# Four layers of attention, gated recurrence, convolution and routed experts

A Trainium2 kernel in raw Bass, and a series of changes to it. Each change is traced through the code, then its result is given.

The kernel runs `DEPTH` = 4 layers over 256 tokens, held as two chunks of 128: attention in layers 0 and 3, `hgrn` in layer 1, a convolution in layer 2, each followed by a router and experts. Weight units are loaded into slots, each with its own `unit_in` semaphore. PE fills PSUM banks, and ScalarE and VectorE drain them into regions of a few large SBUF buffers whose bytes are reused from phase to phase. `plan` lists the fills ahead of time and gives each one a bank, a number on `bank_filled`, a drainer and a count on `drained_by`; `free` makes PE wait until the earlier user of a bank has been drained. All ordering between engines comes from such hand-written semaphore waits.

## The inputs

The reference program's inputs, by name, type and shape:

~~~text
x: float32 [1, 256, 1024]
ln_mix_g: float32 [4, 1024]
ln_mix_b: float32 [4, 1024]
ln_ffn_g: float32 [4, 1024]
ln_ffn_b: float32 [4, 1024]
fox_w_in: float32 [2, 1024, 3088]
fox_b_f: float32 [2, 16]
fox_w_out: float32 [2, 1024, 1024]
hgrn_w_in: float32 [1, 1024, 4096]
hgrn_lb_logits: float32 [4, 1024]
hgrn_norm_g: float32 [1, 128]
hgrn_w_out: float32 [1, 1024, 1024]
conv_w_in: float32 [1, 1024, 3072]
conv_w: float32 [1, 3, 1024]
conv_w_out: float32 [1, 1024, 1024]
moe_w_group: float32 [4, 1024, 4]
moe_b_group: float32 [4, 4]
moe_w_expert: float32 [4, 1024, 32]
moe_b_expert: float32 [4, 32]
moe_w_gate: float32 [4, 32, 1024, 256]
moe_w_up: float32 [4, 32, 1024, 256]
moe_w_down: float32 [4, 32, 256, 1024]
~~~

## The kernel

This version passes the check below. Parts that the changes do not touch are left out, as marked.

~~~python
import math
from contextlib import ExitStack
import numpy as np
import concourse.bass as bass
from concourse import mybir
F32 = mybir.dt.float32
I32 = mybir.dt.int32
ACT = mybir.ActivationFunctionType
ALU = mybir.AluOpType
AX = mybir.AxisListType.X
P = 128
D = 1024
KD = D // P
T = 256
TC = T // P
DEPTH = 4
HEADS, HD = 16, 64
HH, HK = 8, 128
CW = 3
NG, EG = 4, 8
NE = NG * EG
ED = 256
FC = ED // P
HB = 512
NH = D // HB
LN_EPS, RMS_EPS = 1e-5, 1e-6
ALPHA = float((2 * DEPTH) ** 0.25)
BIG = 1e30
QE = 4
W = P // QE
NQ = NE // QE
NW = T // W
GU = 4
QU = GU + FC
UNIT = 4096
RING = 6
EARLY = 3
SLOTS = RING + EARLY
PARTS = 4
WINDOW_LIMIT = W
MORE = (NW - 1) * NQ
FREE = 1
KINDS = [layer % 3 for layer in range(DEPTH)]
IN_UNITS = {0: 6, 1: 8, 2: 6}
WEIGHTS_FIRST = {0: range(4), 1: (2, 3), 2: range(6)}
HGRN_ORDER = [2, 3, 0, 1, 4, 5, 6, 7]
MIX_UNITS = {k: n + NH for k, n in IN_UNITS.items()}
MIX_AT = [sum(MIX_UNITS[KINDS[i]] + NQ * QU for i in range(l)) for l in range(DEPTH)]
MOE_AT = [MIX_AT[l] + MIX_UNITS[KINDS[l]] for l in range(DEPTH)]
PACKED = MOE_AT[-1] + NQ * QU
# ... lines 51 to 54 left out
    def put(unit, slot):
        held[slot] += 1
        at[unit], nth[unit] = slot, held[slot]
# ... lines 58 to 66 left out
SLOT_OF, NTH = slot_plan()
LEVELS = [64, 32, 16, 8, 4, 2, 1]
NL = len(LEVELS) + 1
DIRECT = 3
NM = NL - DIRECT
# ... lines 72 to 97 left out
CONST, CONST_AT = constants()
EARLY_AT = 6160
O_AT = EARLY_AT + UNIT
# ... lines 101 to 105 left out
    def add(self, key, bank, drainer):
        self.no[key] = len(self.no) + 1
        self.bank[key], self.drainer[key] = bank, drainer
        self.of[drainer] += 1
        self.count[key] = self.of[drainer]
        self.before[key] = self.user.get(bank)
        self.user[bank] = key
    def mark(self, name, banks):
        self.before[name] = [self.user[b] for b in banks if b in self.user]
def plan():
    f = Fills()
    turn = [0]
    def rot(n, base=0):
        turn[0] += 1
        return base + turn[0] % n
# ... lines 121 to 125 left out
    for l in range(DEPTH):
# ... lines 127 to 134 left out
            for h in range(NH):
                for c in range(TC):
                    f.add(("v", l, h, c), rot(8), "A")
            for h in range(HEADS + 3):
                if h < HEADS:
                    f.add(("S", l, h), rot(8), "V")
                if 2 <= h < HEADS + 2:
                    f.add(("PT", l, h - 2), rot(8), "A")
                if h >= 3:
                    f.add(("O", l, h - 3), rot(8), "V")
        elif kind == 1:
            for h in range(NH):
                f.add(("lb", l, h), rot(8), "A")
                f.add(("omlb", l, h), rot(8), "A")
            for h in range(NH):
                for c in range(TC):
                    f.add(("fg", l, h, c), rot(8), "A")
            for m in range(4):
                f.add(("q", l, m), rot(8), "A")
            for c in range(TC):
                for half in range(2):
                    f.add(("kT", l, c, half), rot(8), "A")
            for name in "ig":
                for h in range(NH):
                    for c in range(TC):
                        f.add((name, l, h, c), rot(8), "A")
            for h in range(HH + 2):
                if h < HH:
                    for c in range(TC):
                        for b in range(2):
# ... lines 165 to 188 left out
FILLS = plan()
def build(nc, a, out):
    with ExitStack() as ctx:
        def sb(name, shape, dt=F32):
            return ctx.enter_context(nc.sbuf_tensor(name, shape, dt))
        def sem(name):
            return ctx.enter_context(nc.semaphore(name))
# ... lines 196 to 207 left out
        psum = ctx.enter_context(nc.psum_tensor("psum", [P, 8, HB], F32))
        def table(name):
            return const[:, CONST_AT[name][0]:CONST_AT[name][1]]
# ... lines 211 to 215 left out
        def region(t, at, shape):
            n = int(np.prod(shape))
            v = t[:, at:at + n]
            if len(shape) == 1:
                return v
            names = "abcd"[:len(shape)]
            spec = f"p ({' '.join(names)}) -> p {' '.join(names)}"
            return v.rearrange(spec, **{k: s for k, s in zip(names[:-1], shape[:-1])})
# ... lines 224 to 234 left out
        pT = region(extra, 1152, [2, 384])
        psums = region(extra, 1920, [HEADS, TC])
        nmax = region(extra, 1952, [3, TC])
        rsum = region(extra, 1958, [2, TC])
        oT = region(work, 0, [KD, T])
        affine = region(work, EARLY_AT, [2, D])
        qT = region(work, 0, [HH, T])
        kT = region(work, 2048, [HH, T])
        fg = region(work, 4096, [TC, D])
        i_sb = region(work, 6144, [TC, D])
        sg_sb = region(work, 8192, [TC, D])
        lbs = region(work, O_AT, [2, D])
        lb_diag = region(work, 6144, [2, KD, P])
        qk = region(extra, 0, [2, TC, NL, P])
        masked = region(extra, 4096, [NM, P])
        scT = region(extra, 5120, [2, 3, P])
        square = region(extra, 5888, [TC, P])
        norm_g = region(small, 384, [HK])
        ssq = region(small, 336, [TC, HH])
        ssq_t = region(small, 352, [TC, HH])
        rms = region(small, 368, [TC, HH])
        bT = region(work, 0, [KD, T])
        PADT = T + CW - 1
        zT = region(work, 2048, [KD, PADT])
        yT = region(work, 2048 + KD * PADT, [KD, T])
# ... lines 260 to 280 left out
        m2 = region(small, 164, [TC, NG])
        dge = region(small, 208, [TC, NG + 1])
        ege = region(small, 218, [TC, NG + 1])
        gsum = region(small, 228, [TC])
        den = region(small, 230, [TC])
        w1 = region(small, 232, [TC])
        w2 = region(small, 234, [TC])
        cmax = region(small, 236, [1])
        lb_in_sb = region(small, 240, [DEPTH, KD])
        lb_e = region(small, 272, [DEPTH, KD])
        lb_m = region(small, 304, [KD])
        lb_s = region(small, 312, [KD])
        lb_v = region(small, 320, [2, KD])
        picked = region(work, 5120, [TC, NE])
        gates = region(work, 5184, [TC, NE])
        rank = region(work, 5248, [TC, NE])
        a1 = region(work, 5312, [TC, NE])
        a2 = region(work, 5376, [TC, NE])
        le = region(work, 5440, [TC, NE])
        ranks = region(work, 5504, [TC, NE])
        const_in, b_in, w_r_in, wf_in, taps_in, lb_in, cum_in, norm_in = (
            sem(n) for n in ("const_in", "b_in", "w_r_in", "wf_in", "taps_in", "lb_in", "cum_in", "norm_in"))
        x_in = [sem(f"x_in{c}") for c in range(TC)]
        affine_in, last_in, tables_in = sem("affine_in"), sem("last_in"), sem("tables_in")
        unit_in = [sem(f"unit_in{s}") for s in range(SLOTS)]
# ... lines 306 to 324 left out
        MOE = ("sel_ready", "gathered", "xw_ready", "silu_ready", "h_ready", "hT_filled", "hT_ready",
# ... lines 326 to 331 left out
        def spare(sems):
            return FREE if sems is more else 0
        def filled(key):
            return bank_filled, FILLS.no[key]
        def drained(key):
            return drained_by[FILLS.drainer[key]], FILLS.count[key]
        def bank(key, n=HB, at=0):
            return psum[:, FILLS.bank[key], at:at + n]
        def landed(*unit):
            return unit_in[SLOT_OF[unit]], 16 * NTH[unit]
# ... lines 342 to 344 left out
        def moe_used(l, v):
            return unit_used, NQ * QU * l + v + 1
# ... lines 347 to 354 left out
        def more_path(eng, l, runs, body):
            eng.wait_ge(most_ready, l + 1)
            over = eng.value_load(most[0:1, l:l + 1], min_val=0, max_val=1)
            with eng.If(over > 0):
                body(l, runs)
            return over + runs
# ... lines 361 to 394 left out
            def experts(l):
                for v in range(NQ * QU):
                    if v < SLOTS:
                        slot_freed(l, v)
                    else:
                        sp.wait_ge(*moe_used(l, v - SLOTS))
                    load(MOE_AT[l] + v, "moe", l, v)
            def load_quad(l, q, u, to, into):
                sp.dma_start(to, a["units"][bass.ds(q * QU + (MOE_AT[l] + u), 1)].rearrange("n p c -> p (n c)")).then_inc(into, 16)
# ... lines 404 to 425 left out
        def _(pool):
            def small_loads():
                pool.dma_start(lb_in_sb, a["hgrn_lb_logits"].rearrange("r (p k) -> p r k", k=KD)).then_inc(lb_in, 16)
                pool.dma_start(b_router[:, :, 0:NG], a["moe_b_group"].partition_broadcast(P)).then_inc(b_in, 16)
                pool.dma_start(b_router[:, :, NG:], a["moe_b_expert"].partition_broadcast(P)).then_inc(b_in, 16)
                pool.dma_start(norm_g, a["hgrn_norm_g"][0].partition_broadcast(P)).then_inc(norm_in, 16)
                for w in range(CW):
                    pool.dma_start(taps[:, w, :], a["conv_w"][0, w].rearrange("(k p) -> p k", p=P),
                                   allow_slow_non_contiguous=True).then_inc(taps_in, 16)
            def load_last_affine():
                l = DEPTH - 1
                pool.wait_ge(*moe_used(l, [v for v in range(NQ * QU) if SLOT_OF["moe", l, v] == RING][-1]))
                for g, name in enumerate(("ln_ffn_g", "ln_ffn_b")):
                    pool.dma_start(affine[:, g, :], a[name][l].partition_broadcast(P)).then_inc(last_in, 16)
            pool.dma_start(affine_t[:].rearrange("p j g k -> p (j g k)"), a["affine"]).then_inc(affine_in, 16)
            for l in range(DEPTH):
                kind, j = KINDS[l], KINDS[:l].count(KINDS[l])
                if kind == 0:
                    if l:
                        pool.wait_ge(x_ready[1], 4 * l - 2)
                    pool.dma_start(wf, a["fox_w_f"][j].rearrange("(k p) c -> p k c", p=P)).then_inc(wf_in, 16)
                    pool.dma_start(bf, a["fox_b_f"][j].partition_broadcast(P)).then_inc(wf_in, 16)
                if l == 0:
                    pool.wait_ge(part_in[-1], 16)
                    small_loads()
                if l:
                    pool.wait_ge(*filled(("logits", l - 1)))
                pool.dma_start(w_router[:, :, 0:NG], a["moe_w_group"][l].rearrange("(k p) c -> p k c", p=P)).then_inc(w_r_in, 16)
                pool.dma_start(w_router[:, :, NG:], a["moe_w_expert"][l].rearrange("(k p) c -> p k c", p=P)).then_inc(w_r_in, 16)
                if l:
                    pool.wait_ge(x_ready[1], 4 * l)
                if kind == 0:
                    nc.gpsimd.memset(qa[64:66, :, :], 1.0).then_inc(ones_set, 1)
                    pool.wait_ge(*drained(("f", l)))
                    nc.gpsimd.memset(ka[64:66, :, :], 1.0).then_inc(ones_set, 1)
                    pool.wait_ge(ones_set, 2 * (j + 1))
                    pool.wait_ge(*drained(("cum", l)))
                    pool.dma_start(qa[65:66, :, :], cum[0:HEADS, 0:1, :]).then_inc(cum_in, 16)
                    pool.dma_start(ka[64:65, :, :], cum[0:HEADS, 1:2, :]).then_inc(cum_in, 16)
                elif kind == 1:
                    for h in range(HH):
                        pool.wait_ge(*drained(("E", l, h, TC - 1, 1)))
                        for i, m in enumerate(LEVELS):
                            e = qk[:, h % 2, :, i, :].rearrange("p c (b s m) -> p c b s m", s=2, m=m)[:, :, :, 0, :]
# ... lines 470 to 477 left out
        def _(pe):
            for s in (first["hT_filled"], more["hT_filled"], more["unit_used"], more["combined"]):
                pe.sem_inc(s, FREE)
            pe.wait_ge(const_in, 16)
            def free(key):
                before = FILLS.before[key]
                for b in before if isinstance(before, list) else [before] if before else []:
                    pe.wait_ge(*drained(b))
            def keep_busy(n, bank_no):
                for _ in range(n):
                    nc.tensor.matmul(psum[:, bank_no, :], ident, const[:, 0:HB], start=True, stop=True)
            def transposes(key, parts):
                free(key)
                for i, t in enumerate(parts):
                    last = nc.tensor.transpose(bank(key, P, i * P), t, ident)
                last.then_inc(bank_filled, 1)
            def x_transposes(j, chunks=range(TC)):
                for c in chunks:
                    if j < 0:
                        pe.wait_ge(x_in[c], 16)
                    for half in range(2):
                        if j >= 0:
                            pe.wait_ge(x_ready[c], 2 * j + half + 1)
                        transposes(("xT", j, c, half), [x[:, c, (4 * half + i) * P:(4 * half + i + 1) * P] for i in range(4)])
# ... lines 502 to 505 left out
            def weights_unit(l, n, name, m0):
                pe.wait_ge(*landed("mix", l, n))
                w = slot("mix", l, n).rearrange("p (s k c) -> p s k c", s=HB // P, k=KD)
                for m in range(2):
                    key = (name, l, m0 + m)
                    free(key)
                    for s in range(2):
                        if (l, n) == (0, 0) and 2 * m + s:
                            pe.wait_ge(part_in[2 * m + s - 1], 16)
                        for k in range(KD):
                            if (n, m, s) == (0, 0, 0):
                                for c in range(TC):
                                    wait_xT(2 * l - 1, c, k)
                            last = nc.tensor.matmul(bank(key, T, s * T), w[:, 2 * m + s, k, :], xT[:, k, :],
                                                    start=(k == 0), stop=(k == KD - 1))
                    last.then_inc(bank_filled, 1)
            def tokens_unit(l, n, name, h):
                pe.wait_ge(*landed("mix", l, n))
                w = slot("mix", l, n).rearrange("p (k c) -> p k c", k=KD)
                for c in range(TC):
                    key = (name, l, h, c)
                    free(key)
                    for k in range(KD):
                        if n == 0:
                            wait_xT(2 * l - 1, c, k)
                        last = nc.tensor.matmul(bank(key), xT[:, k, c * P:(c + 1) * P], w[:, k, :],
                                                start=(k == 0), stop=(k == KD - 1))
                    last.then_inc(bank_filled, 1)
            def residual(chunks=range(TC)):
                for c in chunks:
                    for k in range(KD):
                        nc.tensor.matmul(psum[:, 4 + NH * c + k // 4, k % 4 * P:(k % 4 + 1) * P], xT[:, k, c * P:(c + 1) * P], alpha_i,
                                         start=(k % 4 == 0), stop=False, skip_group_check=True)
            def output_projection(l, lhs):
                for h in range(NH):
                    n = IN_UNITS[KINDS[l]] + h
                    pe.wait_ge(*landed("mix", l, n))
                    w = slot("mix", l, n).rearrange("p (k c) -> p k c", k=KD)
                    for c in range(TC):
                        for k in range(KD):
                            last = nc.tensor.matmul(psum[:, 4 + NH * c + h, :], lhs[:, k, c * P:(c + 1) * P], w[:, k, :],
                                                    start=False, stop=(k == KD - 1), skip_group_check=True)
                        if h == NH - 1:
                            last.then_inc(z_ready, 1)
                    if h == 0:
                        last.then_inc(half_ready, 1)
# ... lines 552 to 557 left out
            def attention(l, j):
# ... lines 559 to 576 left out
                nc.tensor.matmul(psum[0:HEADS, FILLS.bank[key], P:T], lf[:, 1, :], tri,
                                 start=False, stop=True).then_inc(bank_filled, 1)
                for m in range(2):
                    tokens_unit(l, 4 + m, "v", m)
                pe.wait_ge(*drained(("q", l, 3)))
                pe.wait_ge(*drained(("k", l, 3)))
                pe.wait_ge(*drained(("v", l, 1, 1)))
                pe.wait_ge(cum_in, 32 * (j + 1))
                for h in range(HEADS + 3):
                    if h < HEADS:
# ... lines 587 to 589 left out
                        nc.tensor.matmul(bank(key, T, P), qa[0:66, h, P:T], ka[0:66, h, :],
                                         start=True, stop=True).then_inc(bank_filled, 1)
                    if 2 <= h < HEADS + 2:
                        g = h - 2
# ... lines 594 to 596 left out
                        for i in range(3):
                            last = nc.tensor.transpose(bank(key, P, i * P), sm[:, g % 3, i * P:(i + 1) * P], ident)
                        last.then_inc(bank_filled, 1)
                    if h >= 3:
                        g = h - 3
                        key = ("O", l, g)
                        free(key)
                        pe.wait_ge(*drained(("PT", l, g)))
                        pair = slice((g // 2) * P, (g // 2 + 1) * P)
                        nc.tensor.matmul(bank(key, P), pT[:, g % 2, 0:P], v_sb[:, 0, pair], start=True, stop=True)
                        nc.tensor.matmul(bank(key, P, P), pT[:, g % 2, P:T], v_sb[:, 0, pair], start=True, stop=False)
                        nc.tensor.matmul(bank(key, P, P), pT[:, g % 2, T:3 * P], v_sb[:, 1, pair],
                                         start=False, stop=True).then_inc(bank_filled, 1)
                o_transposes(l, lambda c: drained(("O", l, HEADS - 1)))
                free(("z banks", l))
                residual()
                pe.wait_ge(*drained(("oT", l, 1, 0)))
                pe.wait_ge(*drained(("oT", l, 1, 1)))
                output_projection(l, oT)
            def hgrn(l):
                pe.wait_ge(diag_ready, 2)
                flat = lb_diag.rearrange("p s m k -> p s (m k)")
                for h in range(NH):
                    for s, name in enumerate(("lb", "omlb")):
                        free((name, l, h))
                        nc.tensor.matmul(bank((name, l, h)), ones, flat[:, s, h * HB:(h + 1) * HB],
                                         start=True, stop=True).then_inc(bank_filled, 1)
                for m in range(2):
                    tokens_unit(l, m, "fg", m)
                for m in range(2):
                    weights_unit(l, 2 + m, "q", 2 * m)
                for c in range(TC):
                    for half in range(2):
                        pe.wait_ge(fg_ready, TC * half + c + 1)
                        transposes(("kT", l, c, half),
                                   [fg[:, c, (4 * half + i) * P:(4 * half + i + 1) * P] for i in range(4)])
                for m in range(2):
                    tokens_unit(l, 4 + m, "i", m)
                for m in range(2):
                    tokens_unit(l, 6 + m, "g", m)
                pe.wait_ge(*drained(("q", l, 3)))
                pe.wait_ge(log_ready, 4)
                pe.wait_ge(*drained(("i", l, 1, 1)))
                for h in range(HH + 2):
                    if h < HH:
                        for c in range(TC):
                            for b in range(2):
# ... lines 644 to 648 left out
                                else:
                                    nc.tensor.matmul(bank(key, 3 * P), lfh, spans[:, HB:HB + 3 * P], start=True, stop=True)
                                    last = nc.tensor.matmul(bank(key, P, 3 * P), lfh, tri, start=True, stop=True)
                                last.then_inc(bank_filled, 1)
                    if 1 <= h <= HH:
                        g = h - 1
# ... lines 655 to 658 left out
                        nc.tensor.matmul(bank(key, P), qk[:, g % 2, 0, NL - 1, :], qk[:, g % 2, 1, NL - 1, :],
                                         start=True, stop=True).then_inc(bank_filled, 1)
                        for c in range(TC):
                            key = ("sc", l, g, c)
# ... lines 663 to 697 left out
            def convolution(l):
                for i, name in enumerate("bch"):
                    for m in range(2):
                        weights_unit(l, 2 * i + m, name, 2 * m)
                free(("z banks", l))
                residual()
                pe.wait_ge(y_conv, 4)
                output_projection(l, yT)
# ... lines 706 to 779 left out
            def experts(l):
                gather(first, l * NQ, 0, 0)
                gather(first, l * NQ, 0, 1, 2)
                for q in range(NQ):
                    units = [("moe", l, q * QU + u) for u in range(QU)]
                    quad(first, l * NQ + q, q % 2, [(slot(*u), landed(*u)) for u in units], q < NQ - 1, q == NQ - 1)
# ... lines 786 to 790 left out
                        gather(more, n, 0, 1)
                        quad(more, n, 0, [(ring[:, u, :], (more_in[u], n * 16 + 16)) for u in range(QU)], False, True)
            x_transposes(-1)
            runs = 0
            for l in range(DEPTH):
                if KINDS[l] == 0:
                    attention(l, KINDS[:l].count(0))
                elif KINDS[l] == 1:
                    hgrn(l)
                else:
                    convolution(l)
                pe.wait_ge(w_r_in, 32 * (l + 1))
                x_transposes(2 * l, [0])
                free(("xT", 2 * l, 1, 0))
                keep_busy(1, FILLS.bank["xT", 2 * l, 1, 0])
                x_transposes(2 * l, [1])
                free(("logits", l))
                for c in range(TC):
                    for k in range(KD):
                        wait_xT(2 * l, c, k)
                        last = nc.tensor.matmul(bank(("logits", l), NG + NE, c * 64), xT[:, k, c * P:(c + 1) * P],
                                                w_router[:, k, :], start=(k == 0), stop=(k == KD - 1))
                last.then_inc(bank_filled, 1)
                residual()
                key = ("rank", l)
                free(key)
                pe.wait_ge(picked_ready, l + 1)
                nc.tensor.matmul(bank(key, NE), strict, picked[:, 0, :], start=True, stop=True)
                nc.tensor.matmul(bank(key, 2 * NE, NE), ones, picked[:, 0, :].unsqueeze(1).to_broadcast([P, 2, NE]),
                                 start=True, stop=False)
                nc.tensor.matmul(bank(key, NE, NE), strict, picked[:, 1, :], start=False, stop=False)
                nc.tensor.matmul(bank(key, NE, 2 * NE), ones, picked[:, 1, :], start=False, stop=True).then_inc(bank_filled, 1)
                keep_busy(1, FILLS.bank["logits", l])
                free(("moe banks", l))
                experts(l)
                runs = more_path(pe, l, runs, experts_more)
                if l < DEPTH - 1:
                    free(("xT", 2 * l + 1, 0, 0))
                    keep_busy(3, FILLS.bank["xT", 2 * l + 1, 0, 0])
                    x_transposes(2 * l + 1)
        @block.scalar
        def _(act):
            steps = [0]
            def step(ins):
                steps[0] += 1
                ins.then_inc(act_step, 1)
                act.wait_ge(act_step, steps[0])
            def drain(key, dst, src, func=ACT.Copy, **kw):
                act.wait_ge(*filled(key))
                nc.scalar.activation(dst, src, func, **kw).then_inc(drained_by["A"], 1)
            def scaled(j, k, dst, src):
                return nc.scalar.activation(dst, src, ACT.Identity, scale=affine_t[:, j, 0, k:k + 1], bias=affine_t[:, j, 1, k:k + 1])
            def x_drains(j):
                for half in range(2):
                    key = ("xT", j, 0, half)
                    if j < 0:
                        drain(key, xT[:, 4 * half:4 * half + 4, 0:P], bank(key).rearrange("p (k t) -> p k t", k=4))
                        continue
                    act.wait_ge(*filled(key))
                    for i in range(4):
                        ins = scaled(j, 4 * half + i, xT[:, 4 * half + i, 0:P], bank(key, P, i * P))
                    ins.then_inc(drained_by["A"], 1)
            def o_drains(l):
                for c in range(TC):
                    key = ("oT", l, c, 0)
                    drain(key, oT[:, 0:4, c * P:(c + 1) * P], bank(key).rearrange("p (k t) -> p k t", k=4))
            def inverse_roots(of, mid, to, ready, n, done, **kw):
                act.wait_ge(ready, n)
                step(nc.scalar.activation(mid, of, ACT.Ln, **kw))
                nc.scalar.activation(to, mid, ACT.Exp, scale=-0.5).then_inc(done, 1)
            def norm(j):
                def normalised(c):
                    act.wait_ge(nmr_ready, j + 1)
                    for h in range(NH):
                        nc.scalar.activation(x[:, c, h * HB:(h + 1) * HB], psum[:, 4 + NH * c + h, :], ACT.Identity,
# ... lines 866 to 872 left out
            def attention(l, j):
                act.wait_ge(lfz_ready, j + 1)
                step(nc.scalar.activation(lf_t, lf_z, ACT.Abs))
                step(nc.scalar.activation(lf_t, lf_t, ACT.Exp, scale=-1.0))
                nc.scalar.preload_act_table_set("natural_log")
                nc.scalar.activation(lf_t, lf_t, ACT.Ln, bias=1.0).then_inc(lfe_ready, 1)
                nc.scalar.preload_act_table_set("natural_log_exp_and_others")
                for m in range(4):
                    key = ("q", l, m)
                    act.wait_ge(*filled(key))
                    for s in range(2):
                        ins = nc.scalar.activation(qa[0:HD, 4 * m + s:4 * m + s + 3:2, :],
                                                   psum[HD * s:HD * (s + 1), FILLS.bank[key], :].rearrange("p (m t) -> p m t", m=2),
                                                   ACT.Copy, scale=HD ** -0.5)
                    ins.then_inc(drained_by["A"], 1)
                if l == 0:
                    act.wait_ge(lbx_ready, 1)
                    nc.scalar.activation(lb_e, lb_e, ACT.Exp).then_inc(lbe_ready, 1)
                for h in range(NH):
                    for c in range(TC):
                        drain(("v", l, h, c), v_sb[:, c, h * HB:(h + 1) * HB], bank(("v", l, h, c)))
                for h in range(HEADS + 2):
                    if h >= 2:
                        drain(("PT", l, h - 2), pT[:, h % 2, :], bank(("PT", l, h - 2), 3 * P))
                    if h < HEADS:
                        act.wait_ge(nmax_ready, j * HEADS + h + 1)
                        for c in range(TC):
                            cols = slice(0, P) if c == 0 else slice(P, 3 * P)
                            e = sm[:, h % 3, cols]
                            ins = nc.scalar.activation(e, e, ACT.Exp, scale=-1.0,
                                                       bias=nmax[:, h % 3, c:c + 1], accum_out=psums[:, h, c:c + 1])
                        ins.then_inc(p_ready, 1)
                o_drains(l)
            def hgrn(l):
                for h in range(NH):
                    for s, name in enumerate(("lb", "omlb")):
                        drain((name, l, h), lbs[:, s, h * HB:(h + 1) * HB], bank((name, l, h)))
                for h in range(NH):
                    for c in range(TC):
                        drain(("fg", l, h, c), fg[:, c, h * HB:(h + 1) * HB], bank(("fg", l, h, c)), ACT.Sigmoid)
                nc.scalar.preload_act_table_set("natural_log")
                for m in range(4):
                    drain(("q", l, m), qT[:, 2 * m:2 * m + 2, :], bank(("q", l, m)).rearrange("p (m t) -> p m t", m=2))
                for c in range(TC):
                    for half in range(2):
                        key = ("kT", l, c, half)
                        drain(key, kT[:, 4 * half:4 * half + 4, c * P:(c + 1) * P],
                              bank(key).rearrange("p (k t) -> p k t", k=4), ACT.Copy, scale=-1.0, bias=1.0)
                        f = fg[:, c, half * HB:(half + 1) * HB]
                        nc.scalar.activation(f, f, ACT.Ln).then_inc(log_ready, 1)
                for name, to, func in (("i", i_sb, ACT.Copy), ("g", sg_sb, ACT.Silu)):
                    for h in range(NH):
                        for c in range(TC):
                            drain((name, l, h, c), to[:, c, h * HB:(h + 1) * HB], bank((name, l, h, c)), func)
                nc.scalar.preload_act_table_set("natural_log_exp_and_others")
                for h in range(HH + 2):
                    if h < HH:
                        for c in range(TC):
                            for b in range(2):
                                key = ("E", l, h, c, b)
                                drain(key, qk[:, h % 2, c, 4 * b:4 * b + 4, :],
                                      bank(key).rearrange("p (i t) -> p i t", i=4), ACT.Exp)
                    if 1 <= h <= HH:
                        drain(("X", l, h - 1), scT[:, (h - 1) % 2, 2, :], bank(("X", l, h - 1), P))
                    if h >= 2:
                        g = h - 2
                        act.wait_ge(*filled(("pv", l, g)))
                        act.wait_ge(ssq_ready, g)
                        for c in range(TC):
                            ins = nc.scalar.activation(square[:, c, :], bank(("pv", l, g), P, c * P), ACT.Square,
                                                       accum_out=ssq[:, c, g:g + 1])
                        ins.then_inc(ssq_ready, 1)
                inverse_roots(ssq, ssq_t, rms, ssqe_ready, 1, rms_seed)
                o_drains(l)
            def convolution(l):
                act.wait_ge(pad_set, 1)
                for name, to in (("b", bT), ("c", zT[:, :, CW - 1:PADT])):
                    for m in range(4):
                        drain((name, l, m), to[:, 2 * m:2 * m + 2, :], bank((name, l, m)).rearrange("p (m t) -> p m t", m=2))
            def tokens(l, sems, n, par, half, at=1):
                act.wait_ge(sems["gathered"], n * 2 + half + 1)
                for i in range(4):
                    ins = scaled(2 * l, 4 * half + i, xw[:, par, 4 * half + i, :], psum[:, at, i * P:(i + 1) * P])
                ins.then_inc(sems["xw_ready"], 1)
# ... lines 957 to 964 left out
            def experts(l):
                tokens(l, first, l * NQ, 0, 0)
                tokens(l, first, l * NQ, 0, 1, 2)
                with act.Fori(0, NQ // 2 - 1) as i:
                    for par in range(2):
                        quad(l, first, i * 2 + (l * NQ + par), par, True)
                for par in range(2):
                    quad(l, first, l * NQ + NQ - 2 + par, par, par == 0)
# ... lines 973 to 1007 left out
        def _(dve):
            v = nc.vector
            steps = [0]
            def step(ins):
                steps[0] += 1
                ins.then_inc(dve_step, 1)
                dve.wait_ge(dve_step, steps[0])
            def over(t, n):
                return t.unsqueeze(len(t.shape)).to_broadcast([*t.shape, n])
# ... lines 1017 to 1029 left out
            def o_drains(l):
                for c in range(TC):
                    key = ("oT", l, c, 1)
                    dve.wait_ge(*filled(key))
                    v.tensor_copy(oT[:, 4:8, c * P:(c + 1) * P],
                                  bank(key).rearrange("p (k t) -> p k t", k=4)).then_inc(drained_by["V"], 1)
# ... lines 1036 to 1090 left out
            def attention(l, j):
# ... lines 1092 to 1101 left out
                for m in range(4):
                    key = ("k", l, m)
                    dve.wait_ge(*filled(key))
                    for s in range(2):
                        ins = v.tensor_copy(ka[0:HD, 4 * m + s:4 * m + s + 3:2, :],
                                            psum[HD * s:HD * (s + 1), FILLS.bank[key], :].rearrange("p (m t) -> p m t", m=2))
                    ins.then_inc(drained_by["V"], 1)
                key = ("cum", l)
                dve.wait_ge(*filled(key))
                c16 = psum[0:HEADS, FILLS.bank[key], 0:T]
                v.tensor_copy(cum[0:HEADS, 0, :], c16)
                v.tensor_scalar(cum[0:HEADS, 1, :], c16, -1.0, None, ALU.mult).then_inc(drained_by["V"], 1)
                if l == 0:
                    lower_bounds()
                for h in range(HEADS + 3):
                    if h < HEADS:
                        key = ("S", l, h)
                        dve.wait_ge(*filled(key))
                        if h >= 3:
                            dve.wait_ge(*filled(("PT", l, h - 3)))
                        s = sm[:, h % 3, :]
                        v.tensor_tensor(s, causal, bank(key, 3 * P), ALU.subtract).then_inc(drained_by["V"], 1)
                        dve.wait_ge(*drained(key))
                        v.tensor_reduce(nmax[:, h % 3, 0:1], s[:, 0:P], AX, ALU.min)
                        v.tensor_reduce(nmax[:, h % 3, 1:2], s[:, P:3 * P], AX, ALU.min).then_inc(nmax_ready, 1)
                    if h >= 3:
# ... lines 1128 to 1130 left out
                        step(v.reciprocal(rsum[:, g % 2, :], psums[:, g, :]))
                        dve.wait_ge(*filled(key))
                        for c in range(TC):
                            ins = v.tensor_scalar(o_sb[:, c, g * HD:(g + 1) * HD], bank(key, HD, c * P + (g % 2) * HD),
                                                  rsum[:, g % 2, c:c + 1], None, ALU.mult)
                        ins.then_inc(drained_by["V"], 1)
                o_drains(l)
            def lower_bounds():
                l = KINDS.index(1)
                dve.wait_ge(lb_in, 16)
                step(v.tensor_reduce(lb_m, lb_in_sb.rearrange("p r k -> p k r"), AX, ALU.max))
                v.tensor_tensor(lb_e, lb_in_sb, lb_m.unsqueeze(1).to_broadcast([P, DEPTH, KD]),
                                ALU.subtract).then_inc(lbx_ready, 1)
                dve.wait_ge(lbe_ready, 1)
                step(v.tensor_reduce(lb_s, lb_e.rearrange("p r k -> p k r"), AX, ALU.add))
                step(v.reciprocal(lb_s, lb_s))
                step(v.tensor_reduce(lb_m, lb_e[:, 1:l + 1, :].rearrange("p r k -> p k r"), AX, ALU.add))
                step(v.tensor_tensor(lb_v[:, 0, :], lb_m, lb_s, ALU.mult))
                step(v.tensor_scalar(lb_v[:, 1, :], lb_v[:, 0, :], -1.0, 1.0, ALU.mult, ALU.add))
            def hgrn(l):
                for s in range(2):
                    v.tensor_tensor(lb_diag[:, s].rearrange("p k m -> p (k m)").rearrange("p (m k) -> p m k", k=KD),
                                    over(ident, KD), lb_v[:, s, :].unsqueeze(1).to_broadcast([P, P, KD]),
                                    ALU.mult).then_inc(diag_ready, 1)
                for h in range(NH):
                    for c in range(TC):
                        f, cols = fg[:, c, h * HB:(h + 1) * HB], slice(h * HB, (h + 1) * HB)
                        dve.wait_ge(*drained(("fg", l, h, c)))
                        step(v.tensor_tensor(f, f, lbs[:, 1, cols], ALU.mult))
                        v.tensor_tensor(f, f, lbs[:, 0, cols], ALU.add).then_inc(fg_ready, 1)
                dve.wait_ge(norm_in, 16)
                for h in range(NH):
                    for c in range(TC):
                        g = sg_sb[:, c, h * HB:(h + 1) * HB].rearrange("p (h v) -> p h v", v=HK)
                        dve.wait_ge(*drained(("g", l, h, c)))
                        v.tensor_tensor(g, g, norm_g.unsqueeze(1).to_broadcast([P, 4, HK]), ALU.mult).then_inc(sg_ready, 1)
                dve.wait_ge(sg_ready, 4)
                for h in range(HH + 2):
                    if h < HH:
                        dve.wait_ge(*drained(("E", l, h, TC - 1, 1)))
                        for i, m in enumerate(LEVELS):
                            e = qk[:, h % 2, :, i, :].rearrange("p c (b s m) -> p c b s m", s=2, m=m)[:, :, :, 1, :]
# ... lines 1173 to 1176 left out
                    if 1 <= h <= HH:
                        g = h - 1
                        for c in range(TC):
                            dve.wait_ge(sc_ready, TC * g + c)
                            key = ("sc", l, g, c)
                            dve.wait_ge(*filled(key))
                            v.tensor_tensor(masked[:, 0:NM - 1, :], bank(key).rearrange("p (i t) -> p i t", i=NM - 1),
                                            masks[:, 0:(NM - 1) * P].rearrange("p (i t) -> p i t", i=NM - 1),
                                            ALU.mult).then_inc(drained_by["V"], 1)
                            dve.wait_ge(*filled(("dg", l, g)))
                            ins = v.tensor_tensor(masked[:, NM - 1, :], bank(("dg", l, g), P, c * P), ident, ALU.mult)
                            if c == TC - 1:
                                ins.then_inc(drained_by["V"], 1)
                                dve.wait_ge(*drained(("dg", l, g)))
                            else:
                                step(ins)
                                dve.wait_ge(*drained(key))
                            v.tensor_reduce(scT[:, g % 2, c, :], masked.rearrange("p i t -> p t i"), AX,
                                            ALU.add).then_inc(sc_ready, 1)
                    if h >= 2:
                        g = h - 2
                        key = ("pv", l, g)
                        dve.wait_ge(*filled(key))
                        dve.wait_ge(ssq_ready, g + 1)
                        cols = slice(g * HK, (g + 1) * HK)
# ... lines 1202 to 1249 left out
            def grouped(t):
                return t.rearrange("p c (g e) -> p c g e", g=NG)
# ... lines 1252 to 1309 left out
            def experts(l):
                n0 = l * NQ
                select(first, n0, 0, 0, l)
                with dve.Fori(0, NQ // 2 - 1) as i:
                    for par in range(2):
                        quad(first, i * 2 + (n0 + par),
                             lambda: select(first, i * 2 + (n0 + par + 1), i * (2 * QE) + (par + 1) * QE, 1 - par))
                for par in range(2):
                    q = NQ - 2 + par
                    quad(first, n0 + q, (lambda: select(first, n0 + q + 1, (q + 1) * QE, 1 - par)) if par == 0 else None)
# ... lines 1320 to 1351 left out
INS = ["x", "ln_ffn_g", "ln_ffn_b", "fox_b_f", "hgrn_lb_logits", "hgrn_norm_g", "conv_w",
# ... lines 1353 to 1375 left out
def packed_affine(inputs):
    rows = [[inputs[f"ln_{sub}_{name}"][l] for name in "gb"] for l in range(DEPTH) for sub in ("mix", "ffn")]
    return np.ascontiguousarray(np.asarray(rows, np.float32).reshape(2 * DEPTH, 2, KD, P).transpose(3, 0, 1, 2).reshape(P, -1))
def kernel(**inputs):
# ... lines 1380 to 1387 left out
    aps = {n: nc.dram_tensor(f"in_{n}", v.shape, mybir.dt.from_np(v.dtype), kind="ExternalInput").ap() for n, v in arrays.items()}
    out = nc.dram_tensor("out", (1, T, D), F32, kind="ExternalOutput").ap()
# ... lines 1390 to 1393 left out
~~~

## The check

Each version is built for the chip and then run in the instruction-level simulator with its race detector on. The run must end, and the outputs must be finite and agree with the reference within bounds. A version can fail by a data race (a PSUM bank conflict among them), a semaphore race, a deadlock, NaN or inf, wrong values, a read of memory that it has not written, or a refusal by the build. The simulator fills memory that was never written with NaN and refuses most reads of bytes that still belong to an earlier tile.

## Change 1, to the kernel above

~~~diff
--- before.py
+++ after.py
@@ -144,11 +144,10 @@
                     f.add(("O", l, h - 3), rot(8), "V")
         elif kind == 1:
             for h in range(NH):
-                f.add(("lb", l, h), rot(8), "A")
-                f.add(("omlb", l, h), rot(8), "A")
-            for h in range(NH):
                 for c in range(TC):
                     f.add(("fg", l, h, c), rot(8), "A")
+            for h in range(NH):
+                f.add(("lb", l, h), rot(8), "A")
             for m in range(4):
                 f.add(("q", l, m), rot(8), "A")
             for c in range(TC):
@@ -244,7 +243,7 @@
         i_sb = region(work, 6144, [TC, D])
         sg_sb = region(work, 8192, [TC, D])
         lbs = region(work, O_AT, [2, D])
-        lb_diag = region(work, 6144, [2, KD, P])
+        lb_diag = region(work, 6144, [KD, P])
         qk = region(extra, 0, [2, TC, NL, P])
         masked = region(extra, 4096, [NM, P])
         scT = region(extra, 5120, [2, 3, P])
@@ -290,7 +289,7 @@
         lb_e = region(small, 272, [DEPTH, KD])
         lb_m = region(small, 304, [KD])
         lb_s = region(small, 312, [KD])
-        lb_v = region(small, 320, [2, KD])
+        lb_v = region(small, 320, [KD])
         picked = region(work, 5120, [TC, NE])
         gates = region(work, 5184, [TC, NE])
         rank = region(work, 5248, [TC, NE])
@@ -614,15 +613,13 @@
                 pe.wait_ge(*drained(("oT", l, 1, 1)))
                 output_projection(l, oT)
             def hgrn(l):
-                pe.wait_ge(diag_ready, 2)
-                flat = lb_diag.rearrange("p s m k -> p s (m k)")
-                for h in range(NH):
-                    for s, name in enumerate(("lb", "omlb")):
-                        free((name, l, h))
-                        nc.tensor.matmul(bank((name, l, h)), ones, flat[:, s, h * HB:(h + 1) * HB],
-                                         start=True, stop=True).then_inc(bank_filled, 1)
                 for m in range(2):
                     tokens_unit(l, m, "fg", m)
+                pe.wait_ge(diag_ready, 1)
+                for h in range(NH):
+                    free(("lb", l, h))
+                    nc.tensor.matmul(bank(("lb", l, h)), ones, lb_diag.rearrange("p m k -> p (m k)")[:, h * HB:(h + 1) * HB],
+                                     start=True, stop=True).then_inc(bank_filled, 1)
                 for m in range(2):
                     weights_unit(l, 2 + m, "q", 2 * m)
                 for c in range(TC):
@@ -905,12 +902,14 @@
                 o_drains(l)
             def hgrn(l):
                 for h in range(NH):
-                    for s, name in enumerate(("lb", "omlb")):
-                        drain((name, l, h), lbs[:, s, h * HB:(h + 1) * HB], bank((name, l, h)))
-                for h in range(NH):
                     for c in range(TC):
                         drain(("fg", l, h, c), fg[:, c, h * HB:(h + 1) * HB], bank(("fg", l, h, c)), ACT.Sigmoid)
                 nc.scalar.preload_act_table_set("natural_log")
+                for h in range(NH):
+                    key, cols = ("lb", l, h), slice(h * HB, (h + 1) * HB)
+                    act.wait_ge(*filled(key))
+                    nc.scalar.activation(lbs[:, 1, cols], bank(key), ACT.Copy, scale=-1.0, bias=1.0)
+                    nc.scalar.activation(lbs[:, 0, cols], bank(key), ACT.Copy).then_inc(drained_by["A"], 1)
                 for m in range(4):
                     drain(("q", l, m), qT[:, 2 * m:2 * m + 2, :], bank(("q", l, m)).rearrange("p (m t) -> p m t", m=2))
                 for c in range(TC):
@@ -1145,17 +1144,16 @@
                 step(v.tensor_reduce(lb_s, lb_e.rearrange("p r k -> p k r"), AX, ALU.add))
                 step(v.reciprocal(lb_s, lb_s))
                 step(v.tensor_reduce(lb_m, lb_e[:, 1:l + 1, :].rearrange("p r k -> p k r"), AX, ALU.add))
-                step(v.tensor_tensor(lb_v[:, 0, :], lb_m, lb_s, ALU.mult))
-                step(v.tensor_scalar(lb_v[:, 1, :], lb_v[:, 0, :], -1.0, 1.0, ALU.mult, ALU.add))
+                step(v.tensor_tensor(lb_v, lb_m, lb_s, ALU.mult))
             def hgrn(l):
-                for s in range(2):
-                    v.tensor_tensor(lb_diag[:, s].rearrange("p k m -> p (k m)").rearrange("p (m k) -> p m k", k=KD),
-                                    over(ident, KD), lb_v[:, s, :].unsqueeze(1).to_broadcast([P, P, KD]),
-                                    ALU.mult).then_inc(diag_ready, 1)
+                v.tensor_tensor(lb_diag.rearrange("p k m -> p (k m)").rearrange("p (m k) -> p m k", k=KD),
+                                over(ident, KD), lb_v.unsqueeze(1).to_broadcast([P, P, KD]),
+                                ALU.mult).then_inc(diag_ready, 1)
                 for h in range(NH):
                     for c in range(TC):
                         f, cols = fg[:, c, h * HB:(h + 1) * HB], slice(h * HB, (h + 1) * HB)
                         dve.wait_ge(*drained(("fg", l, h, c)))
+                        dve.wait_ge(*drained(("lb", l, h)))
                         step(v.tensor_tensor(f, f, lbs[:, 1, cols], ALU.mult))
                         v.tensor_tensor(f, f, lbs[:, 0, cols], ALU.add).then_inc(fg_ready, 1)
                 dve.wait_ge(norm_in, 16)
~~~

The `omlb` matmuls are dropped, the `lb` fills move after `fg`, and ScalarE writes both halves of `lbs` from the `lb` bank. Two things are to be checked: whether `plan` lists the fills in the order in which `hgrn` fills and drains them, and whether both halves of `lbs` are complete when `drained(("lb", l, h))` lets VectorE read them.

On PE, the two `tokens_unit(l, m, "fg", m)` calls make four `fg` fills, the loop over `NH` makes two `lb` fills, and `weights_unit` then makes four `q` fills. ScalarE drains in the same order, with one increment of `drained_by["A"]` per key. `plan` lists four, two and four, without `omlb`, so `FILLS.no` and `FILLS.count` match the increments. The first bank reused among these ten is the first `fg` bank, taken by `q` 2, and ScalarE drains that `fg` first of all. `pe.wait_ge(diag_ready, 1)` is met by VectorE's single increment, which stands before its loop over `fg`.

For each `h`, ScalarE writes `lbs[:, 1, cols]` without an increment and then `lbs[:, 0, cols]` with `.then_inc(drained_by["A"], 1)`. The Trainium skill's page "PSUM — Partial Sum Buffer" states that ScalarE's queue is strict FIFO and that an update attached to an engine instruction fires on completion. VectorE waits for that count before it reads either half, so both halves are complete.

Verdict: it passes the check.

Result: the version passed the check.

## Change 2, on top of change 1

~~~diff
--- before.py
+++ after.py
@@ -144,10 +144,11 @@
                     f.add(("O", l, h - 3), rot(8), "V")
         elif kind == 1:
             for h in range(NH):
+                f.add(("lb", l, h), rot(8), "A")
+                f.add(("omlb", l, h), rot(8), "A")
+            for h in range(NH):
                 for c in range(TC):
                     f.add(("fg", l, h, c), rot(8), "A")
-            for h in range(NH):
-                f.add(("lb", l, h), rot(8), "A")
             for m in range(4):
                 f.add(("q", l, m), rot(8), "A")
             for c in range(TC):
~~~

In `plan`, the `lb` fills return to before `fg` and `omlb` fills are added again, while the engine code stays as it was. Two things are to be checked: whether `FILLS.no` and `FILLS.count` match the increments that `hgrn` makes on `bank_filled` and `drained_by["A"]`, and whether each drain that `free` awaits can happen before PE passes that wait.

`plan` now numbers `lb` 0, `omlb` 0, `lb` 1, `omlb` 1 as fills n+1 to n+4, the four `fg` as n+5 to n+8, and `q` from n+9; the "A" counts run alike from a. The code still fills four `fg`, two `lb`, then `q`, and never an `omlb`. ScalarE's four `fg` waits therefore ask for n+5 to n+8, which PE reaches with `lb` 0, `lb` 1, `q` 0 and `q` 1. The `lb` waits that follow, n+1 and n+3, hold nothing back.

`rot(8)` gives `q` 2 the bank of `lb` 1, eight turns earlier. Its `free` waits for a+3, meant as the drain of `lb` 1, but ScalarE's third `fg` drain supplies that count. PE then writes `q` 2 while ScalarE, synchronised only to n+8, reads `lb` 1 from that bank. Nothing orders the two accesses.

`q` 0 has likewise replaced `lb` 0, but n+7 orders that write before ScalarE's read, so it is only wrong data.

Verdict: it fails with a data race.

Result: the version failed with a data race.

~~~text
PsumBankConflict: PSUM bank conflict (core 0): Activation READ(psum) and the earlier PE WRITE(psum) both use PSUM bank 3, partitions 0-31, and nothing orders them: the earlier instruction is PE instruction #1114 and engine Activation is only synchronized with PE instructions through #1107. Two engines may not access one 2048-byte PSUM bank within the same 32-partition quadrant at the same time, reads included and whether or not their bytes overlap (here partitions 0-127 on PE and 0-127 on Activation): the bank is one single-ported RAM per partition and the hardware does not arbitrate. On trn2 the NEFF runs to completion and NRT reports TRAINIUM_NC_ERROR_TYPE_PSUM_COLLISION (NRT_EXEC_COMPLETED_WITH_ERR, code 1004), a colliding read can return corrupted data and a colliding Activation or DVE write is mostly dropped; measured for every pairing of a PE write, an Activation read or write and a DVE read or write in one block, clean across quadrants and across banks. Order the two with a semaphore wait, or put them on different banks. (neuron-cc's scheduler fences such pairs, in a pass concourse does not run; Tile serializes the accesses to each PSUM bank.)
[cut]
~~~

## Change 3, on top of change 1

~~~diff
--- before.py
+++ after.py
@@ -1153,7 +1153,6 @@
                     for c in range(TC):
                         f, cols = fg[:, c, h * HB:(h + 1) * HB], slice(h * HB, (h + 1) * HB)
                         dve.wait_ge(*drained(("fg", l, h, c)))
-                        dve.wait_ge(*drained(("lb", l, h)))
                         step(v.tensor_tensor(f, f, lbs[:, 1, cols], ALU.mult))
                         v.tensor_tensor(f, f, lbs[:, 0, cols], ALU.add).then_inc(fg_ready, 1)
                 dve.wait_ge(norm_in, 16)
~~~

VectorE's wait on `drained(("lb", l, h))` is removed from the loop of `hgrn` that scales and shifts `fg`. Two things are to be checked: whether the wait on `drained(("fg", l, h, c))` orders ScalarE's writes of both halves of `lbs` before VectorE's reads, and whether every `fg_ready` increment follows an update of `fg` made with the finished `lbs`.

Let a be the count of `drained_by["A"]` when `hgrn` starts. In the version it starts from, `plan` gives the four `fg` keys a+1 to a+4, and `lb` 0 and `lb` 1 a+5 and a+6. ScalarE's code writes `lbs` only after the fourth `fg` drain. With the wait gone, VectorE's multiply for `h` = 0, `c` = 0 may start at a+1, and it reads `lbs[:, 1, cols]`, columns 0 to 511 of that half. ScalarE's write of those columns waits only on `act.wait_ge(*filled(key))`, a count that PE makes without any later VectorE work. Neither access waits for the other, so the read and the write race; even the last `fg` wait, a+4, lies below a+5.

`fg_ready` is incremented by the add after `step(...)`, and `step` orders VectorE only with itself. The count can therefore rise on an `fg` formed from whatever bytes `lbs` held. Those wrong values are a second fault; the unordered access to `lbs` is met first.

Verdict: it fails with a data race.

Result: the version failed with a data race.

~~~text
RaceCondition: Single-core race (core 0)
WRITE(work) without proper synchronization with prior op READ(work) which is DVE instruction #243, but this WRITE is only synchronized with DVE instructions through #240.
Prior Instruction I-8647 : DVE TensorTensor wait:S[drained_act]>=34 out=[dt.float32@work_set+5120:[[18448, 128], [1, 512]]] in=[dt.float32@work_set+5120:[[18448, 128], [1, 512]], dt.float32@work_set+11280:[[18448, 128], [1, 512]]] op=AluOpType.mult  update:S[dve_step]++1
Current Instruction I-7208 : ACT Activation wait:S[bank_filled]>=85 out=[dt.float32@work_set+11280:[[18448, 128], [1, 512]]] in=[dt.float32@psum_set+2560:[[4096, 128], [1, 512]], 1, -1, 0] func=ActivationFunctionType.Copy 
~~~
